# A change to a kernel

A Trainium2 kernel in raw Bass. Each change is traced through the code before it is run; then its result is given, and at the end why.

## The inputs

From the reference program:

~~~python
D_MODEL = 1024
BATCH = 1
SEQ = 256
DEPTH = 2
MEM_LEN = 256
EPS = 1e-6
SB_HEADS = 8
SB_HEAD_DIM = 64
SB_WIDTH = SB_HEADS * SB_HEAD_DIM
SB_BLOCK = 128
GLA_HEADS = 4
GLA_DK = 64
GLA_DV = 128
GLA_KW = GLA_HEADS * GLA_DK
GLA_VW = GLA_HEADS * GLA_DV
GLA_GATE_RANK = 16
GLA_GATE_TAU = 16.0
GLA_CHUNK = 64
CA_HEADS = 4
CA_HEAD_DIM = 128
CA_WIDTH = CA_HEADS * CA_HEAD_DIM
N_BRANCH = 3
IN_SPLITS = (SB_WIDTH, SB_WIDTH, SB_WIDTH, GLA_KW, GLA_KW, GLA_VW, GLA_GATE_RANK, GLA_VW, CA_WIDTH, N_BRANCH * D_MODEL)
IN_WIDTH = 3 * SB_WIDTH + 2 * GLA_KW + 2 * GLA_VW + GLA_GATE_RANK + CA_WIDTH + N_BRANCH * D_MODEL
D_FF = 2816
N_EXPERTS = 8
TOP_K = 2
D_FF_EXPERT = 3584
N_DENSE = (DEPTH + 1) // 2
N_MOE = DEPTH // 2
kernel_name = 'hybrid_sb_gla_memxattn_moe_trunk'
_drawn_inputs = setup_inputs
def setup_inputs(seed: int = 0) -> dict:
    key = jax.random.key(seed)
    ks = jax.random.split(key, 24)
    f32 = jnp.float32
    L = DEPTH
    def nrm(k, shape, fan_in):
        return jax.random.normal(k, shape, f32) * (fan_in ** -0.5)
    def gain(k, shape):
        return 1.0 + 0.1 * jax.random.normal(k, shape, f32)
    return {
        'x': jax.random.normal(ks[0], (BATCH, SEQ, D_MODEL), f32),
        'mem': jax.random.normal(ks[1], (BATCH, MEM_LEN, D_MODEL), f32),
        'mix_norm_g': gain(ks[2], (L, D_MODEL)),
        'w_in': nrm(ks[3], (L, D_MODEL, IN_WIDTH), D_MODEL),
        'sb_q_g': gain(ks[4], (L, SB_HEAD_DIM)),
        'sb_k_g': gain(ks[5], (L, SB_HEAD_DIM)),
        'gla_a_up': nrm(ks[6], (L, GLA_GATE_RANK, GLA_KW), GLA_GATE_RANK),
        'gla_a_b': 0.1 * jax.random.normal(ks[7], (L, GLA_KW), f32),
        'gla_o_g': gain(ks[8], (L, GLA_DV)),
        'ca_q_g': gain(ks[9], (L, CA_HEAD_DIM)),
        'ca_k_g': gain(ks[10], (L, CA_HEAD_DIM)),
        'mem_norm_g': gain(ks[11], (L, D_MODEL)),
        'w_mem_kv': nrm(ks[12], (L, D_MODEL, 2 * CA_WIDTH), D_MODEL),
        'w_br_sb': nrm(ks[13], (L, SB_WIDTH, D_MODEL), SB_WIDTH),
        'w_br_gla': nrm(ks[14], (L, GLA_VW, D_MODEL), GLA_VW),
        'w_br_ca': nrm(ks[15], (L, CA_WIDTH, D_MODEL), CA_WIDTH),
        'w_out': nrm(ks[16], (L, D_MODEL, D_MODEL), D_MODEL),
        'ffn_norm_g': gain(ks[17], (L, D_MODEL)),
        'ff_w_gate_up': nrm(ks[18], (N_DENSE, D_MODEL, 2 * D_FF), D_MODEL),
        'ff_w_down': nrm(ks[19], (N_DENSE, D_FF, D_MODEL), D_FF),
        'moe_w_router': nrm(ks[20], (N_MOE, D_MODEL, N_EXPERTS), D_MODEL),
        'moe_w_gate_up': nrm(ks[21], (N_MOE, N_EXPERTS, D_MODEL, 2 * D_FF_EXPERT), D_MODEL),
        'moe_w_down': nrm(ks[22], (N_MOE, N_EXPERTS, D_FF_EXPERT, D_MODEL), D_FF_EXPERT),
    }
def setup_inputs(seed=0):
    import zlib
    import numpy as np
    out = dict(_drawn_inputs(seed))
    spreads = {}
    factors = {'ca_q_g': 2.844}
    for name, (base, spread) in spreads.items():
        noise = np.random.default_rng([zlib.crc32(name.encode()), seed]).standard_normal(out[name].shape)
        drawn = base * np.exp(spread * noise) if base else spread * noise
        out[name] = __import__('jax').numpy.asarray(drawn.astype(out[name].dtype))
    for name, factor in factors.items():
        out[name] = (out[name] * factor).astype(out[name].dtype)
    return out
~~~

## The kernel

This version passes the check below. Parts that the changes do not touch are left out, as marked.

~~~python
from contextlib import ExitStack
import concourse.bass as bass
from concourse import mybir
F32 = mybir.dt.float32
F32R = mybir.dt.float32r
I32 = mybir.dt.int32
U32 = mybir.dt.uint32
ALU = mybir.AluOpType
ACT = mybir.ActivationFunctionType
AX = mybir.AxisListType
P = 128
SEQ, DM, MEM = 256, 1024, 256
NT = SEQ // P
# ... lines 14 to 17 left out
SB_HEADS, SB_DH = 8, 64
GLA_HEADS, GLA_DK, GLA_DV, GLA_CHUNK, GATE_RANK, GATE_TAU = 4, 64, 128, 64, 16, 16.0
CA_HEADS, CA_DH = 4, 128
BRANCHES = 3
D_FF, EXPERTS, D_EXP = 2816, 8, 3584
# ... lines 23 to 28 left out
RAW, SPLIT = 5, 5
# ... lines 30 to 33 left out
EXP_RAW, LOAD = 21, 3
# ... lines 35 to 41 left out
STEP = [(c, min(DM, D_EXP - c)) for c in range(0, D_EXP, DM)]
STEPS = len(STEP)
GU = [KT * 2 * w // EXP_SLAB for _, w in STEP]
DN = [w // P * DM // EXP_SLAB for _, w in STEP]
EXP_SLABS = sum(GU) + sum(DN)
SINGLE_SLOTS = 2
SINGLE = SINGLE_SLOTS * EXP_SLABS
END = EXP_SLABS - 2 * LOAD
HT = DM // P
LANE, LANES = 32, 4
OUT = DM // LANES
# ... lines 53 to 57 left out
def column(n):
    return slice(n, n + 1) if type(n) is int else bass.ds(n, 1)
def is_first(i):
    return type(i) is int and i == 0
WIDE_BLOCKS, FEW_BLOCKS = 3, 2
CAP, FEW = WIDE_BLOCKS * LANE, FEW_BLOCKS * LANE
BLOCKS_AT = (3, 2, 3, 2, 3, 3, 2)
# ... lines 65 to 67 left out
SLOTS = EXPERTS + OVER
# ... lines 69 to 86 left out
def product_table(w_in, w_mem_kv, w_br, w_out, ff_gu, ff_down):
    table = []
    def add(name, layer, kind, lhs, slabs, width, banks, taker):
# ... lines 90 to 92 left out
        p.before = [q for q in table if q.banks & banks][-3:]
# ... lines 94 to 98 left out
    def cols(name, layer, w, c, width, lhs, taker, pair=None):
# ... lines 100 to 133 left out
def trunk(nc, x_in, mem_in, mix_norm_g, w_in, sb_q_g, sb_k_g, gla_a_up, gla_a_b, gla_o_g, ca_q_g,
# ... lines 135 to 139 left out
    PRE = len(flat)
    tokens = x_in[0].rearrange("(t p) d -> p t d", p=P)
    memory_in = mem_in[0].rearrange("(t p) d -> p t d", p=P)
    result = out[0].rearrange("(t p) d -> p t d", p=P)
    with ExitStack() as ctx:
        def sb(name, shape, dt=F32):
            return ctx.enter_context(nc.sbuf_tensor(name, shape, dt))
        def sem(name):
            return ctx.enter_context(nc.semaphore(name))
        xs = sb("xs", [P, NT, DM])
# ... lines 150 to 153 left out
        half = sb("half", [P, 16])
# ... lines 155 to 165 left out
        with ExitStack() as trunk_only:
            def early(name, shape, dt=F32):
                return trunk_only.enter_context(nc.sbuf_tensor(name, shape, dt))
# ... lines 169 to 193 left out
        hs = sb("hs", [P, WIDE_BLOCKS * STEP[0][1] // LANES])
# ... lines 195 to 203 left out
        exp_slots = [exp_raw[:, n, :] for n in range(EXP_RAW)] + [exp_extra[:, :]]
# ... lines 205 to 250 left out
        slot_pos, slot_comb = sm(400, NT, SLOTS + 1), sm(432, NT, SLOTS + 1)
        before, excess, start_at = sm(464, E), sm(472, E), sm(480, E)
# ... lines 253 to 255 left out
        pa = ctx.enter_context(nc.psum_tensor("pa", [P, 4 * BW], F32))
        ps = ctx.enter_context(nc.psum_tensor("ps", [P, 4 * BW], F32))
        raw_ready = [sem(f"raw_ready{i}") for i in range(RAW)]
        hi_ready, lo_ready, slab_used = sem("hi_ready"), sem("lo_ready"), sem("slab_used")
        taken = {"act": sem("act_took"), "dve": sem("dve_took"), "rows": sem("tile_took")}
        tile_done, left_done = sem("tile_done"), sem("left_done")
        side_ready, side_free = sem("side_ready"), sem("side_free")
        first_tile = [sem("mem_tile0_loaded"), sem("mem_tile1_loaded")]
        mem_reloaded, first_gain = sem("mem_reloaded"), sem("first_gain")
        x_loaded, gain_loaded, gains_loaded = (sem(n) for n in (
            "x_loaded", "gain_loaded", "gains_loaded"))
        consts = sem("consts")
        norm_sq, norm_ms, norm_rs, norm_done = (sem(f"norm_{n}") for n in ("sq", "ms", "rs", "done"))
        turn_ready, turn_hi, turn_lo = sem("turn_ready"), sem("turn_hi"), sem("turn_lo")
        head_ms, head_rs, head_scaled, head_done = (sem(f"head_{n}") for n in (
            "ms", "rs", "scaled", "done"))
        sb_sp, sb_uu, sb_um, sb_min, sb_exp, sb_wm, sb_hi, sb_tri, sb_u_hi, sb_u_lo = (
            sem(f"sb_{n}") for n in ("softplus", "u", "u_masked", "arg", "weight", "weight_masked",
                                     "hi", "tri", "u_hi", "u_lo"))
        gla_lg, gla_la, gla_exp, gla_dec, gla_sc, gla_zero, gla_mask, gla_state, \
            gla_o, gla_scaled, gla_hi = (sem(f"gla_{n}") for n in (
                "lg", "la", "exp", "dec", "scores", "zero", "masked", "states", "o",
                "scaled", "hi"))
        ca_max, ca_exp, ca_scaled, ca_pt, ca_ptv, ca_hi = (sem(f"ca_{n}") for n in (
            "max", "exp", "scaled", "pT_act", "pT_dve", "hi"))
        branch_lo = sem("branch_lo")
        merge_step = sem("merge_step")
        ff_h, ff_hi, ff_lo = (sem(f"ff_{n}") for n in ("h", "hi", "lo"))
        act_step, dve_step, pool_step = sem("act_step"), sem("dve_step"), sem("pool_step")
        r_const, r_assign, r_gap, r_wd, r_table = (sem(f"route_{n}") for n in (
            "consts", "assigned", "gap", "weights", "table"))
        route_loaded, route_h, route_turned, route_act, route_dve, route_logit, route_pos, \
            route_count = (sem(f"route_{n}") for n in (
                "w_loaded", "h", "turned", "x_act", "x_dve", "logits", "positions", "counts"))
        sel_ready, route_sum, route_folded = sem("sel_ready"), sem("route_sum"), sem("route_folded")
        route_part, route_copied = sem("route_parts"), sem("route_copied")
        gathered, x_ready, pos_ready, selt_turned, selt_ready = (sem(n) for n in (
# ... lines 293 to 303 stand in the diff
                return 16 * (rounds * (i - SINGLE_SLOTS) + j // EXP_RAW + 1)
            known = rounds * (len(BLOCKS_AT) - SINGLE_SLOTS)
            each = sum(n < END for n in range(j % EXP_RAW, EXP_SLABS, EXP_RAW))
            return i * (16 * each) + 16 * (known + j // EXP_RAW + 1 - each * len(BLOCKS_AT))
        def place(i, j):
            n = i * EXP_SLABS + j if type(i) is int else SINGLE
            return PLACES[(n + TURN) % FIRST_RAW if n < SINGLE else j % EXP_RAW]
        def wait_slab(pe, i, j):
            if type(i) is int and i * EXP_SLABS + j < SINGLE:
                n = i * EXP_SLABS + j
                pe.wait_ge(first_ready[n % FIRST_RAW], 16 * (n // FIRST_RAW + 1))
            elif j >= END and type(i) is not int:
                pe.wait_ge(end_ready[j - END], i * 16 + 16 * (1 - len(BLOCKS_AT)))
            elif j % LOAD == 0:
                pe.wait_ge(more_ready[j % EXP_RAW // LOAD], load_ready(i, j))
# ... lines 319 to 321 left out
        def token_column(i, b):
            if is_first(i):
                return (b + 1) * BW
            return DM + (BW if type(i) is int and i == 1 else 0) + b * OUT
        def banks_before(i):
            known = min(i, len(BLOCKS_AT)) if type(i) is int else len(BLOCKS_AT)
            return sum(len(token_banks(n, b)) for n, b in enumerate(BLOCKS_AT[:known])) + (i - known)
        def lanes_wide(s):
            return STEP[s][1] // LANES
        def hidden_chunks(s):
            return lanes_wide(s) // LANE
        def gate_up(s, h, blocks):
            w = lanes_wide(s)
            return pa[:, 0:blocks * BW].rearrange("p (b c) -> p b c", c=BW)[:, :, h * w:(h + 1) * w]
        def hidden_rows(s, blocks):
            w = lanes_wide(s)
            return hs[:, 0:blocks * w].rearrange("p (b c) -> p b c", c=w)
# ... lines 339 to 351 left out
        def in_order(side_work, product, alone):
# ... lines 353 to 360 left out
            def finish(name=None):
                while waiting and (name is None or any(n == name for n, _ in waiting)):
# ... lines 363 to 424 left out
        LEFT, RIGHT = slice(0, BW), slice(BW, DM)
# ... lines 426 to 448 left out
        def _(sp):
# ... lines 450 to 456 left out
            def after_last(*turn):
                return max(s + 1 for s in range(PRE - RAW, PRE) if s % RAW in turn)
            def first_slabs():
                for j in (21, 0, 1, 2, 3, 4, 20, 5, 6, 7, 17, 18, 8, 9, 10, 13, 11, 14, 12, 15, 16, 19):
# ... lines 461 to 466 left out
                    elif j == 20:
                        sp.wait_ge(slab_used, branch1.end)
                    elif j == 5:
                        sp.wait_ge(branch_lo, BRANCHES + 3)
                    elif j == 17:
                        sp.wait_ge(slab_used, last_gate.end)
# ... lines 473 to 478 left out
                    elif j == 13:
                        sp.wait_ge(slab_used, after_last(3, 4))
                    elif j == 11:
                        sp.wait_ge(lo_ready, after_last(4))
                        sp.wait_ge(slab_used, after_last(0))
                    elif j == 14:
                        sp.wait_ge(slab_used, after_last(0, 1))
                    elif j == 12:
                        sp.wait_ge(slab_used, after_last(1, 2))
                    elif j == 15:
                        sp.wait_ge(slab_used, after_last(2, 3))
                    elif j == 16:
                        sp.wait_ge(slab_used, after_last(4))
# ... lines 492 to 495 left out
                    sp.dma_start(exp_slots[j], moe_slabs[0, n // LOAD, :, n % LOAD, :])\
                        .then_inc(first_ready[n], 16)
                    yield
            def single_slabs(e, i, js):
                for j in js:
                    sp.wait_ge(slab_used, i * EXP_SLABS + (PRE + j + 1 - FIRST_RAW))
                    sp.dma_start(exp_slots[place(i, j)], moe_slabs[bass.ds(e, 1), j // LOAD, :, j % LOAD, :]
                                 .rearrange("e p n -> (e p) n"))\
                        .then_inc(first_ready[(i * EXP_SLABS + j) % FIRST_RAW], 16)
            def expert_slabs(e, i):
                end = EXP_SLABS if type(i) is int else END
                for j in range(0, end, LOAD):
                    sp.wait_ge(slab_used, i * EXP_SLABS + (PRE + j + LOAD - EXP_RAW))
                    n, at = j % EXP_RAW, place(i, j)
                    sp.dma_start(exp_raw[:, at:at + LOAD, :].rearrange("p a n -> p (a n)"),
                                 moe_slabs[bass.ds(e, 1), j // LOAD]
                                 .rearrange("e p a n -> (e p) (a n)"))\
# ... lines 513 to 521 stand in the diff
                    sp.dma_start(xs[:, :, :], tokens).then_inc(x_loaded, 16)
                if s == 8 * RAW:
                    sp.dma_start(route_w[:, :, :], moe_router[0].rearrange("(k p) n -> p k n", p=P))\
                        .then_inc(route_loaded, 16)
                    with nc.allow_non_contiguous_dma(reason="1024 numbers, once"):
                        sp.dma_start(route_g[:, :],
                                     ffn_norm_g[LAYERS - 1].rearrange("(k p) -> p k", p=P))\
# ... lines 529 to 531 left out
                dst = raw_slot(s)[:, 0:sizes[s]]
                if len(src.shape) == 3:
                    dst = dst.rearrange("p (k n) -> p k n", k=src.shape[1])
                sp.dma_start(dst, src).then_inc(raw_ready[s % RAW], 16)
                for _ in range(EARLY.get(PRE - s, 0)):
# ... lines 537 to 539 left out
            single_slabs(0, 0, range(FIRST_RAW, EXP_SLABS))
            sp.wait_ge(r_table, 1)
            slots = sp.value_load(slot_i[0:1, 0:1], min_val=EXPERTS, max_val=SLOTS)
            e = sp.value_load(slot_i[0:1, 2:3], min_val=0, max_val=EXPERTS - 1)
            single_slabs(e, 1, range(EXP_SLABS))
            for i in range(SINGLE_SLOTS, len(BLOCKS_AT)):
                e = sp.value_load(slot_i[0:1, i + 1:i + 2], min_val=0, max_val=EXPERTS - 1)
                expert_slabs(e, i)
# ... lines 548 to 557 stand in the diff
            def link(ins):
                nonlocal steps
                steps += 1
                ins.then_inc(pool_step, 1)
                pool.wait_ge(pool_step, steps)
            gain_order = [g[l] for l in range(LAYERS) for g in (mem_norm_g, mix_norm_g, ffn_norm_g)]
# ... lines 564 to 567 left out
            def start():
                link(pool.memset(half[:, :], -0.5))
# ... lines 570 to 576 left out
            def mixer_constants():
                link(pool.memset(a_up[:, :, :], 0.0))
                for l in range(LAYERS):
                    for i, (g, n) in enumerate(((sb_q_g, SB_DH), (sb_k_g, SB_DH), (gla_o_g, GLA_DV),
# ... lines 581 to 606 left out
            def inverse_root(rstd=nrstd):
                nonlocal norms
                for t in range(NT):
                    norms += 1
                    pool.wait_ge(norm_ms, norms)
                    pool.tensor_tensor(rstd[:, t:t + 1], nms[:, t:t + 1], half[:, 0:1], ALU.pow)\
# ... lines 613 to 741 left out
        def _(act):
# ... lines 743 to 748 left out
            def split(s):
                act.wait_ge(raw_ready[s % RAW], 16 * (s // RAW + 1))
                if s >= SPLIT:
                    act.wait_ge(slab_used, s - SPLIT + 1)
                n = sizes[s]
                dst, raw = w_hi[:, s % SPLIT, 0:n], raw_slot(s)[:, 0:n]
                if n < SLAB:
                    dst, raw = stacked(s)[:, :, 0:GATE_RANK], by_rows(raw)
                act.activation(dst, raw, ACT.Copy).then_inc(hi_ready, 1)
# ... lines 758 to 779 left out
            def turned(dst, banks, t):
# ... lines 781 to 783 left out
                act.activation(dst[:, 0, :, t * P:(t + 1) * P],
                               banks[:, t * DM:(t + 1) * DM].rearrange("p (k t) -> p k t", k=KT),
                               ACT.Copy).then_inc(turn_hi, 1)
# ... lines 787 to 838 left out
            def bank(p, t):
# ... lines 840 to 843 left out
            def product(p, side, finish):
# ... lines 845 to 850 left out
                act.wait_ge(slab_used, p.end)
# ... lines 852 to 873 left out
                dst, func = {"mem_v": (cv, ACT.Copy), "sb_v": (sv, ACT.Copy),
# ... lines 875 to 901 left out
            def sb_work(l):
                for c in range(SB_HEADS // 2):
                    k = 4 * l + c
                    exp_ln_table()
                    if k == 0:
                        act.wait_ge(consts, 2)
                        for n, a in enumerate((neg_tri, neg_one)):
                            act.activation(tri[:, n, :], a[:, :], ACT.Copy).then_inc(sb_tri, 1)
# ... lines 910 to 916 left out
                    act.activation(sb_parts[:, 0], sb_u, ACT.Copy).then_inc(sb_u_hi, 1)
# ... lines 918 to 926 left out
                    act.activation(ot[0][:, 0, c, :], ps[:, 0:SEQ], ACT.Copy).then_inc(sb_hi, 1)
                    yield
            def gla_work(l):
# ... lines 930 to 957 left out
                for par in range(2):
                    src = ps[:, par * BW:(par + 1) * BW].rearrange("p (b t d) -> p t b d", b=2, t=NT)
# ... lines 960 to 968 left out
                for t in range(NT):
                    act.activation(ot[1][:, 0, :, t * P:(t + 1) * P],
                                   ps[:, t * BW:(t + 1) * BW].rearrange("p (h t) -> p h t", h=4),
                                   ACT.Copy, scale=head_gains[:, l, 2:3]).then_inc(gla_hi, 1)
                yield
            def ca_work(l):
# ... lines 975 to 990 left out
                act.activation(pT[:, 0, :, :].rearrange("p h t -> p (h t)"), ps[:, 0:2 * BW],
                               ACT.Copy).then_inc(ca_pt, 1)
# ... lines 993 to 995 left out
                act.activation(ot[0][:, 0, :, :].rearrange("p h t -> p (h t)"), ps[:, 0:2 * BW],
                               ACT.Copy).then_inc(ca_hi, 1)
                yield
            blocks = 0
            def ff_work(width, k0):
# ... lines 1001 to 1004 left out
                for t in range(NT):
                    act.activation(ht[:, 0, k0:k0 + n, t * P:(t + 1) * P],
                                   ps[:, t * BW:t * BW + width].rearrange("p (k t) -> p k t", k=n),
                                   ACT.Copy).then_inc(ff_hi, 1)
# ... lines 1009 to 1017 left out
            def route_copy(t):
                act.wait_ge(route_part, t + 1)
                act.activation(route_s[:, t, :], pa[:, t * DM:t * DM + P], ACT.Copy)\
# ... lines 1021 to 1023 left out
            square(xs, 1, True)
# ... lines 1025 to 1028 left out
            def output(n, blocks):
                act.wait_ge(slab_used, n * EXP_SLABS + PRE)
                act.activation(yf[:, 0, 0:blocks * OUT], ps[:, 0:blocks * OUT], ACT.Copy)\
                    .then_inc(y_hi, 1)
            def expert(i, blocks, blocks_ago, blocks_next):
                used = i * EXP_SLABS + PRE
                if not is_first(i):
                    output(i, blocks_ago)
                for s in range(STEPS):
                    used += GU[s]
                    act.wait_ge(slab_used, used)
# ... lines 1040 to 1043 left out
                    used += DN[s - 1] if s > 0 else 0
            expert(0, blocks_of(0), 0, blocks_of(1))
            act.wait_ge(r_table, 1)
            slots = act.value_load(slot_i[0:1, 0:1], min_val=EXPERTS, max_val=SLOTS)
            for i in range(1, len(BLOCKS_AT)):
                expert(i, blocks_of(i), blocks_of(i - 1), blocks_of(i + 1))
# ... lines 1050 to 1057 stand in the diff
            def link(ins):
                nonlocal steps
                steps += 1
                ins.then_inc(dve_step, 1)
                dve.wait_ge(dve_step, steps)
            done = 0
            def splits_until(n):
                nonlocal done
                while done < min(n, PRE):
                    s, w = done, sizes[done]
                    dve.wait_ge(hi_ready, s + 1)
                    dst, raw = w_lo[:, s % SPLIT, 0:w], raw_slot(s)[:, 0:w]
                    hi = w_hi[:, s % SPLIT, 0:w]
                    if w < SLAB:
                        dst, raw = stacked(s)[:, :, GATE_RANK:], by_rows(raw)
                        hi = stacked(s)[:, :, 0:GATE_RANK]
                    dve.tensor_tensor(dst, raw, hi.bitcast(F32), ALU.subtract)\
# ... lines 1075 to 1082 left out
            def mean_square(t):
                dve.wait_ge(norm_sq, norms + t + 1)
                dve.tensor_scalar(nms[:, t:t + 1], nms[:, t:t + 1], 1.0 / DM, EPS, ALU.mult,
                                  ALU.add).then_inc(norm_ms, 1)
            def normalise(src, t):
# ... lines 1088 to 1090 left out
                dve.scalar_tensor_tensor(out=hn[:, t, :], in0=src[:, t, :], scalar=nrstd[:, t:t + 1],
                                         in1=gain[:, :], op0=ALU.mult, op1=ALU.mult)\
# ... lines 1093 to 1096 left out
            def turned(dst, banks, t):
# ... lines 1098 to 1100 left out
                dve.tensor_tensor(
                    dst[:, 1, :, t * P:(t + 1) * P],
                    banks[:, t * DM:(t + 1) * DM].rearrange("p (k t) -> p k t", k=KT),
                    dst[:, 0, :, t * P:(t + 1) * P].bitcast(F32), ALU.subtract)\
                    .then_inc(turn_lo, 1)
                if banks is ps and t == NT - 1:
                    dve.wait_ge(turn_lo, turns)
                    dve.sem_inc(side_free, 1)
            def start():
                nonlocal norms
                for t in range(NT):
                    dve.wait_ge(first_tile[t], 16)
                    dve.wait_ge(first_gain, 16)
                    dve.tensor_tensor(start_x[t], hn[:, t, :], gain[:, :], ALU.mult)\
# ... lines 1115 to 1179 left out
            def take(p, t):
# ... lines 1181 to 1184 left out
                elif not last_out(p):
                    dve.wait_ge(slab_used, p.end)
                count = NT * (p.nth - 1) + t + 1
                if last_out(p) and t == NT - 1:
                    dve.wait_ge(left_done, 1)
                    dve.tensor_tensor(xs[:, t, LEFT], pa[:, t * DM:t * DM + BW],
                                      xs[:, t, LEFT], ALU.add).then_inc(route_sum, 1)
# ... lines 1192 to 1195 left out
                    dve.wait_ge(slab_used, p.end)
                    dve.tensor_tensor(xs[:, t, RIGHT], pa[:, t * DM + BW:(t + 1) * DM],
                                      xs[:, t, RIGHT], ALU.add).then_inc(route_sum, 1)
# ... lines 1199 to 1202 left out
                if p.name == "out" and t == NT - 1:
# ... lines 1204 to 1206 left out
                    dve.tensor_tensor(xs[:, t, RIGHT], pa[:, t * DM + BW:(t + 1) * DM],
                                      xs[:, t, RIGHT], ALU.add).then_inc(taken["rows"], 1)
# ... lines 1209 to 1218 left out
                dst = hn if b == 0 else gates
# ... lines 1220 to 1228 left out
            def product(p, side, finish):
# ... lines 1230 to 1236 left out
                dve.wait_ge(slab_used, p.end)
# ... lines 1238 to 1253 left out
            def mean_squares(n, dh, ms):
# ... lines 1255 to 1261 left out
                dve.tensor_scalar(ms[:, 0:NT * n], ms[:, 0:NT * n], 1.0 / dh, EPS, ALU.mult,
                                  ALU.add).then_inc(head_ms, 1)
            def head_work(p):
# ... lines 1265 to 1277 left out
                dst, g, c = {"sb_q": (qT, 0, SB_DH ** -0.5), "sb_k": (kT, 1, 1.0),
# ... lines 1279 to 1291 left out
            def sb_work(l):
                for c in range(SB_HEADS // 2):
# ... lines 1294 to 1297 left out
                    dve.scalar_tensor_tensor(out=sb_u, in0=z, scalar=0.0, in1=sb_e, op0=ALU.max,
                                             op1=ALU.add).then_inc(sb_uu, 1)
# ... lines 1300 to 1320 left out
            def gla_work(l):
# ... lines 1322 to 1336 left out
                for t in range(NT):
                    v = ps[:, t * BW:(t + 1) * BW].rearrange("p (a b t) -> p a b t", a=2, b=2)
                    cols = slice(t * P, (t + 1) * P)
# ... lines 1340 to 1375 left out
                dve.tensor_tensor(go, go, gr[:, :, :], ALU.mult).then_inc(gla_scaled, 1)
# ... lines 1377 to 1380 left out
                for t in range(NT):
                    cols = slice(t * P, (t + 1) * P)
# ... lines 1383 to 1391 left out
            def ca_work(l):
# ... lines 1393 to 1405 left out
                dve.tensor_tensor(probs, probs, rstd[:, 0:n].unsqueeze(2).broadcast_to([P, n, MEM]),
                                  ALU.mult).then_inc(ca_scaled, 1)
# ... lines 1408 to 1427 left out
            def ff_work(width, k0):
# ... lines 1429 to 1432 left out
                for t in range(NT):
                    cols = slice(t * P, (t + 1) * P)
# ... lines 1435 to 1466 left out
            dve.tensor_tensor(assign, pick1, pick2, ALU.add).then_inc(r_assign, 1)
# ... lines 1468 to 1487 left out
            dve.tensor_tensor(wd, wd, nrstd[:, :], ALU.mult).then_inc(r_gap, 1)
            def slot_tables():
                dve.sem_inc(added, NT)
# ... lines 1491 to 1540 left out
                for t in range(NT):
                    link(dve.tensor_tensor(mtmp, mk, pos[:, t:t + 1, :].broadcast_to(every_slot),
                                           ALU.mult))
                    link(dve.tensor_reduce(slot_pos[:, t, 0:SLOTS], mtmp, AX.X, ALU.add))
                    link(dve.tensor_tensor(slot_pos[:, t, E:SLOTS], slot_pos[:, t, E:SLOTS], base,
                                           ALU.subtract))
                    link(dve.tensor_tensor(mtmp, mk, comb[:, t:t + 1, :].broadcast_to(every_slot),
                                           ALU.mult))
                    link(dve.tensor_reduce(slot_comb[:, t, 1:1 + SLOTS], mtmp, AX.X, ALU.add))
# ... lines 1550 to 1552 left out
            def name_tokens(i):
                for t in range(NT):
                    dve.tensor_scalar(sel[:, t, :], iota_c[:, 0:CAP], slot_pos[:, t, column(i)],
                                      None, ALU.is_equal).then_inc(sel_ready, 1)
            def name_positions(i):
                dve.tensor_copy(pos_now.unsqueeze(2), slot_pos[:, :, column(i)])\
                    .then_inc(pos_ready, 1)
            by_lane = ps[:, :].rearrange("p (g t c) -> p g t c", g=LANES, t=NT)
            xs_lane = xs[:, :, :].rearrange("p t (g c) -> p t g c", g=LANES)
            def add_slot(i):
                dve.wait_ge(scattered, i)
                for t in range(NT):
                    dve.scalar_tensor_tensor(out=xs_lane[:, t], in0=by_lane[:, :, t, :],
                                             scalar=slot_comb[:, t, column(i)],
                                             in1=xs_lane[:, t], op0=ALU.mult, op1=ALU.add)\
                        .then_inc(added, 1)
# ... lines 1569 to 1577 left out
            def output_lo(n, blocks):
                dve.wait_ge(y_hi, n)
                dve.tensor_tensor(yf[:, 1, 0:blocks * OUT], ps[:, 0:blocks * OUT],
                                  yf[:, 0, 0:blocks * OUT].bitcast(F32), ALU.subtract)\
                    .then_inc(y_ready, 1)
            def expert(i, blocks, blocks_ago, blocks_next):
                used = i * EXP_SLABS + PRE
                if not is_first(i):
                    output_lo(i, blocks_ago)
                for s in range(STEPS):
# ... lines 1588 to 1590 left out
                    dve.wait_ge(slab_used, used)
                    dve.wait_ge(e_silu, i * STEPS + (s + 1))
                    dve.tensor_tensor(hidden_rows(s, blocks), gate_up(s, 1, blocks),
                                      hidden_rows(s, blocks), ALU.mult).then_inc(e_h, 1)
                    dve.wait_ge(e_h, i * STEPS + (s + 1))
                    n = blocks * lanes_wide(s)
                    dve.transpose(hf[:, s % 2, 0:n], hs[:, 0:n]).then_inc(e_turned, 1)
# ... lines 1598 to 1601 left out
                    used += DN[s - 1] if s > 0 else 0
                turn_tokens(i + 1, blocks_next)
            expert(0, blocks_of(0), 0, blocks_of(1))
            dve.wait_ge(r_table, 1)
            slots = dve.value_load(slot_i[0:1, 0:1], min_val=EXPERTS, max_val=SLOTS)
            for i in range(1, len(BLOCKS_AT)):
# ... lines 1608 to 1621 stand in the diff
            def enter():
                nonlocal frees
                if frees:
                    pe.wait_ge(side_free, frees)
                frees += 1
            lhs_of = {"xt0": xt0, "xt1": xt1, "ot0": ot[0], "ot1": ot[1], "ht": ht}
            norms = turns = ffs = 0
            def turn_tokens(normed, banks, t, first=False):
                nonlocal norms, turns
                if banks is ps and t == 0:
# ... lines 1632 to 1635 left out
                src = start_x[t] if first else hn[:, t, :]
                for k in range(KT):
                    ins = pe.transpose(banks[:, t * DM + k * P:t * DM + (k + 1) * P],
                                       src[:, k * P:(k + 1) * P], ident[:, :])
                ins.then_inc(turn_ready, 1)
                turns += 1
            def idle_turns(n, bank):
                for _ in range(n):
                    pe.matmul(pa[:, bank * BW:bank * BW + P], ident[:, :], ident[:, :], start=True,
# ... lines 1645 to 1709 left out
            def product(p, side, finish):
# ... lines 1711 to 1730 left out
                def multiply(n, tiles):
# ... lines 1732 to 1743 left out
                    for kk in range(per):
                        k = n * per + kk
                        for t in tiles:
                            hi, lo = (lhs[:, h, k, t * P:(t + 1) * P] for h in range(2))
                            for c in range(0, p.width, BW):
                                w = min(BW, p.width - c)
                                at = kk * p.width + c
                                if p.kind == "cols":
                                    dst = pa[:, (b + t) * BW:(b + t) * BW + w]
                                else:
                                    dst = pa[:, t * DM + c:t * DM + c + w]
# ... lines 1755 to 1757 left out
                def multiply_halves(group, t):
                    for c in range(2):
                        for i, n in enumerate(group):
# ... lines 1761 to 1766 left out
                            if c == 1:
                                ins.then_inc(slab_used, 1)
# ... lines 1769 to 1774 left out
                for g, group in enumerate(p.groups):
                    if g not in p.by_tile:
                        if g == 0:
                            ready(range(NT))
                        multiply(group[0], range(NT)).then_inc(slab_used, 1)
                        side()
                        continue
                    for t in range(NT):
# ... lines 1783 to 1789 left out
                        for i, n in enumerate(group):
                            ins = multiply(n, [t])
                            last = n == group[-1]
                            if t == NT - 1:
                                ins.then_inc(slab_used, 1)
# ... lines 1795 to 1865 left out
            def gla_work(l):
                enter()
                pe.wait_ge(taken["act"], nth_of("gla_r", l))
                for t in range(NT):
                    dst = ps[:, t * 256:(t + 1) * 256]
# ... lines 1871 to 1895 left out
                for b in range(2):
                    for t in range(NT):
                        for h in range(2):
                            r = slice(h * GLA_DK, (h + 1) * GLA_DK)
                            cols = slice(t * P, (t + 1) * P)
# ... lines 1901 to 2017 left out
            mm(pa[:, BW:BW + NT * E], utri[:, :], assign.rearrange("p t e -> p (t e)"), True, False)
            mm(pa[:, BW + E:BW + 2 * E], ones[:, :], assign[:, 0, :], False, True)\
                .then_inc(route_pos, 1)
            mm(pa[:, 3 * BW:3 * BW + E], ones[:, :], assign[:, 0, :], True, False)
            mm(pa[:, 3 * BW:3 * BW + E], ones[:, :], assign[:, 1, :], False, True)\
                .then_inc(route_count, 1)
            idle_passes(1, 2)
            def gather(n, blocks):
                ends = [part[-1] for part in token_banks(n, blocks)]
                for b in range(blocks):
                    at = token_column(n, b)
                    for t in range(NT):
                        if b == 0:
                            pe.wait_ge(sel_ready, n * NT + (t + 1))
                        for g in range(LANES):
                            ins = mm(lane(ps, g)[:, at:at + OUT],
                                     sel[:, t, b * LANE:(b + 1) * LANE],
                                     hn[:, t, g * OUT:(g + 1) * OUT],
# ... lines 2036 to 2039 left out
            def scatter_slot(n, blocks):
                pe.wait_ge(selt_ready, n)
                pe.wait_ge(y_ready, n)
                for t in range(NT):
                    for b in range(blocks):
                        for part in range(2):
                            for g in range(LANES):
                                c = g * BW + t * OUT
                                ins = mm(ps[:, c:c + OUT],
                                         lane(selT, g)[:, b, t * P:(t + 1) * P],
                                         lane(yf, g)[:, part, b * OUT:(b + 1) * OUT],
                                         b == 0 and part == 0 and t == 0,
                                         b == blocks - 1 and part == 1)
                ins.then_inc(scattered, 1)
            def scatter_last(t, bank):
                for b in range(FEW_BLOCKS):
                    for g in range(LANES):
                        ins = mm(bank[:, g * BW:g * BW + OUT],
                                 lane(selT, g)[:, b, t * P:(t + 1) * P].bitcast(F32),
                                 lane(hs, g)[:, b * OUT:(b + 1) * OUT], b == 0,
                                 b == FEW_BLOCKS - 1)
                return ins
            def turn_choice(i):
                if not is_first(i):
                    pe.wait_ge(added, i * NT + NT)
                pe.wait_ge(pos_ready, i + 1)
# ... lines 2066 to 2069 left out
            def expert(i, blocks, blocks_ago, blocks_next):
                j = 0
                def gate_and_up(s, part):
# ... lines 2073 to 2076 left out
                    for q in part:
                        wait_slab(pe, i, j)
                        for kk in range(n):
                            k = q * n + kk
                            for b in range(blocks):
                                for m, bank in enumerate(banks):
                                    if s == 0 and k == 0 and b == bank[0]:
                                        pe.wait_ge(x_ready, banks_before(i) + (m + 1))
                                for g in range(LANES):
                                    c = kk * LANES * w + g * w
                                    ins = mm(lane(pa, g)[:, b * BW:b * BW + w],
                                             xf[:, (b * KT + k) * LANE:(b * KT + k + 1) * LANE],
                                             exp_slots[place(i, j)][:, c:c + w],
                                             k == 0, k == KT - 1)
                        ins.then_inc(slab_used, 1)
                        j += 1
                def down(s, part):
                    nonlocal j
                    pe.wait_ge(e_turned, i * STEPS + (s + 1))
                    chunks = hidden_chunks(s)
                    n = EXP_SLAB // DM
                    for q in part:
# ... lines 2099 to 2104 stand in the diff
                                    ins = mm(lane(ps, g)[:, b * OUT:(b + 1) * OUT],
                                             hf[:, s % 2, (b * chunks + k) * LANE:
                                                (b * chunks + k + 1) * LANE],
                                             exp_slots[place(i, j)][:, c:c + OUT],
                                             s == 0 and k == 0 and b * OUT % BW == 0,
                                             s == STEPS - 1 and k == HT_END - 1)
                        ins.then_inc(slab_used, 1)
# ... lines 2112 to 2134 left out
            expert(0, blocks_of(0), 0, blocks_of(1))
            pe.wait_ge(r_table, 1)
            slots = pe.value_load(slot_i[0:1, 0:1], min_val=EXPERTS, max_val=SLOTS)
            for i in range(1, len(BLOCKS_AT)):
                expert(i, blocks_of(i), blocks_of(i - 1), blocks_of(i + 1))
            with pe.Fori(len(BLOCKS_AT), slots) as i:
                expert(i, FEW_BLOCKS, FEW_BLOCKS, FEW_BLOCKS)
# ... lines 2142 to 2147 stand in the diff
        "ca_q_g", "ca_k_g", "mem_norm_g", "w_mem_kv", "w_br_sb", "w_br_gla", "w_br_ca", "w_out",
        "ffn_norm_g", "ff_w_gate_up", "ff_w_down", "moe_w_router"]
def expert_slabs_in_order(gate_up, down):
    import numpy as np
    slabs = np.empty((EXPERTS, EXP_SLABS, P, EXP_SLAB), gate_up.dtype)
    j = 0
    def put(rows):
# ... lines 2155 to 2159 left out
    def gate_and_up(s):
        c, w = STEP[s]
        both = gate_up.reshape(EXPERTS, LANES, KT, LANE, 2, D_EXP)[:, :, :, :, :, c:c + w]
        both = both.transpose(0, 2, 1, 3, 4, 5)
        both = both.reshape(EXPERTS, KT, P, 2, LANES, w // LANES).transpose(0, 1, 2, 4, 3, 5)
        put(both.reshape(EXPERTS, KT, P, 2 * w))
    def rows_of_down(s):
        c, w = STEP[s]
        rows = down[:, c:c + w].reshape(EXPERTS, LANES, w // P, LANE, DM)
# ... lines 2169 to 2174 left out
    slabs = slabs.reshape(EXPERTS, EXP_SLABS // LOAD, LOAD, P, EXP_SLAB)
    return np.ascontiguousarray(slabs.transpose(0, 1, 3, 2, 4))
def kernel(**inputs):
# ... lines 2178 to 2183 left out
    for name in _INS + ["moe_slabs"]:
        if name == "moe_slabs":
# ... lines 2186 to 2195 left out
~~~

## The check

Each version is built for the chip and then run in the instruction-level simulator with its race detector on. The run must end, and the outputs must be finite and agree with the reference within bounds. A version can fail by a data race, a semaphore race, a deadlock, NaN or inf, wrong values, a read of memory that it has not written, or a refusal by the build. The simulator fills memory that was never written with NaN and refuses most reads of bytes that still belong to an earlier tile.

## Change 1, to the kernel above

~~~diff
--- before.py
+++ after.py
@@ -293,11 +293,13 @@
             "gathered", "x_ready", "pos_ready", "selt_turned", "selt_ready"))
         e_silu, e_h, e_turned, y_ready, scattered, added = (sem(n) for n in (
             "e_silu", "e_h", "e_turned", "y_ready", "scattered", "added"))
-        y_hi, last_y = sem("y_hi"), sem("last_y")
+        y_hi, last_y, last_y_right = sem("y_hi"), sem("last_y"), sem("last_y_right")
+        last_added = sem("last_added")
         stored, tail_scattered = sem("stored"), sem("tail_scattered")
         first_ready = [sem(f"first_ready{i}") for i in range(FIRST_RAW)]
         more_ready = [sem(f"more_ready{i}") for i in range(EXP_RAW // LOAD)]
         end_ready = [sem(f"end_ready{i}") for i in range(EXP_SLABS - END)]
+        last_half_ready = sem("last_half_ready")
         def load_ready(i, j):
             rounds = EXP_SLABS // EXP_RAW
             if type(i) is int and i < len(BLOCKS_AT):
@@ -513,9 +515,13 @@
                         .then_inc(more_ready[n // LOAD], 16)
                 for j in range(end, EXP_SLABS):
                     sp.wait_ge(slab_used, i * EXP_SLABS + (PRE + j + 1 - EXP_RAW))
-                    sp.dma_start(exp_slots[place(i, j)], moe_slabs[bass.ds(e, 1), j // LOAD, :, j % LOAD, :]
-                                 .rearrange("e p n -> (e p) n"))\
-                        .then_inc(end_ready[j - END], 16)
+                    src = moe_slabs[bass.ds(e, 1), j // LOAD, :, j % LOAD, :].rearrange("e p n -> (e p) n")
+                    dst = exp_slots[place(i, j)]
+                    if j < EXP_SLABS - 1:
+                        sp.dma_start(dst, src).then_inc(end_ready[j - END], 16)
+                        continue
+                    sp.dma_start(dst[:, 0:DM], src[:, 0:DM]).then_inc(end_ready[j - END], 16)
+                    sp.dma_start(dst[:, DM:], src[:, DM:]).then_inc(last_half_ready, 16)
             first = first_slabs()
             for s, src in enumerate(flat):
                 if s == 2:
@@ -548,10 +554,11 @@
             with sp.Fori(len(BLOCKS_AT), slots) as i:
                 e = sp.value_load(slot_i[0:1, bass.ds(i + 1, 1)], min_val=0, max_val=EXPERTS - 1)
                 expert_slabs(e, i)
-            for t in range(NT):
-                sp.wait_ge(added, slots * NT + (t + 1))
-                sp.dma_start(result[:, t, :], xs[:, t, :]).then_inc(stored, 16)
-            sp.wait_ge(stored, NT * 16)
+            for n in range(2 * NT):
+                t, half = n // 2, (LEFT, RIGHT)[n % 2]
+                sp.wait_ge(last_added, n + 1)
+                sp.dma_start(result[:, t, half], xs[:, t, half]).then_inc(stored, 16)
+            sp.wait_ge(stored, 2 * NT * 16)
         @block.gpsimd
         def _(pool):
             steps = 0
@@ -1050,8 +1057,7 @@
             with act.Fori(len(BLOCKS_AT), slots) as i:
                 expert(i, FEW_BLOCKS, FEW_BLOCKS, FEW_BLOCKS)
             act.wait_ge(slab_used, slots * EXP_SLABS + PRE)
-            act.activation(hs[:, 0:FEW_BLOCKS * OUT], ps[:, 0:FEW_BLOCKS * OUT], ACT.Copy)\
-                .then_inc(last_y, 1)
+            act.activation(hs[:, 0:OUT], ps[:, 0:OUT], ACT.Copy).then_inc(last_y, 1)
         @block.vector
         def _(dve):
             steps = 0
@@ -1608,14 +1614,19 @@
                 expert(i, blocks_of(i), blocks_of(i - 1), blocks_of(i + 1))
             with dve.Fori(len(BLOCKS_AT), slots) as i:
                 expert(i, FEW_BLOCKS, FEW_BLOCKS, FEW_BLOCKS)
+            dve.wait_ge(slab_used, slots * EXP_SLABS + PRE)
+            dve.tensor_copy(hs[:, OUT:FEW_BLOCKS * OUT], ps[:, OUT:FEW_BLOCKS * OUT])\
+                .then_inc(last_y_right, 1)
             for t, bank in enumerate((ps, pa)):
                 dve.wait_ge(tail_scattered, t + 1)
-                dve.scalar_tensor_tensor(out=xs_lane[:, t],
-                                         in0=bank[:, :].rearrange("p (g c) -> p g c", g=LANES)
-                                         [:, :, 0:OUT],
-                                         scalar=slot_comb[:, t, column(slots)],
-                                         in1=xs_lane[:, t], op0=ALU.mult, op1=ALU.add)\
-                    .then_inc(added, 1)
+                for h in range(2):
+                    lanes = slice(2 * h, 2 * h + 2)
+                    dve.scalar_tensor_tensor(out=xs_lane[:, t, lanes],
+                                             in0=bank[:, :].rearrange("p (g c) -> p g c", g=LANES)
+                                             [:, lanes, 0:OUT],
+                                             scalar=slot_comb[:, t, column(slots)],
+                                             in1=xs_lane[:, t, lanes], op0=ALU.mult, op1=ALU.add)\
+                        .then_inc(last_added, 1)
         @block.tensor
         def _(pe):
             frees = 0
@@ -2099,6 +2110,8 @@
                         wait_slab(pe, i, j)
                         for kk in range(n):
                             k = q * n + kk
+                            if kk == 1 and j == EXP_SLABS - 1 and type(i) is not int:
+                                pe.wait_ge(last_half_ready, i * 16 + 16 * (1 - len(BLOCKS_AT)))
                             for b in range(blocks):
                                 for g in range(LANES):
                                     c = kk * DM + g * OUT
@@ -2142,6 +2155,7 @@
             pe.wait_ge(x_ready, banks_before(slots + 1))
             pe.wait_ge(selt_ready, slots)
             pe.wait_ge(last_y, 1)
+            pe.wait_ge(last_y_right, 1)
             for t, bank in enumerate((ps, pa)):
                 scatter_last(t, bank).then_inc(tail_scattered, 1)
 _INS = ["x", "mem", "mix_norm_g", "w_in", "sb_q_g", "sb_k_g", "gla_a_up", "gla_a_b", "gla_o_g",
~~~

### Trace

**1. The diff by hunk.**
- Semaphores: adds `last_y_right`, `last_added`, `last_half_ready`.
- SP `expert_slabs`: the last slab of a looped slot becomes two DMAs, columns `0:DM` on `end_ready[...]` and `DM:` on `last_half_ready`.
- SP tail: four stores of `xs[:, t, half]` gated by `last_added`; `stored` must reach 64.
- ACT tail: copies only `ps[:, 0:OUT]` into `hs[:, 0:OUT]`.
- DVE tail: new wait on `slab_used`, new copy of `ps[:, OUT:2*OUT]` into `hs`; each tail add is split by lane pairs.
- PE `down`: extra wait at `kk == 1` of the last slab. PE tail: extra wait on `last_y_right`.

**2. Slab geometry.** STEP widths are 1024, 1024, 1024, 512. `EXP_SLAB` is not printed. The total is 3.5·16384 + 3.5·8192 = 86016 columns. With 2048 columns per slab, EXP_SLABS is 42 = 2·EXP_RAW, END is 36, and 21 raw slots take 172032 bytes per partition. 4096 columns would need 344064 bytes, which SBUF does not hold. The new `dst[:, DM:]` also presumes two DM-wide rows. Then `n = EXP_SLAB // DM` = 2, and `c = kk * DM + g * OUT` puts kk=0 in columns 0..1023 and kk=1 in 1024..2047. The two DMAs match the two kk trips.

**3. `last_half_ready` values.** Static slots call `expert_slabs` with an int `i`, so `end = EXP_SLABS` and the new branch is not reached. The first looped trip, i=7, makes 16; PE waits for 7·16 + 16·(1−7) = 16. At i=8 both are 32. `slots` is at least 8, so trip i=7 exists. The last trip, i=slots−1, needs 16·(slots−6), which is what has been sent.

Can the next trip's DMA fill the count early? SP first waits `slab_used >= i*EXP_SLABS + (PRE + j + 1 - EXP_RAW)`; for j=41 that is slab 20 of slot i, after PE has used slab 41 of slot i−1, which follows PE's own wait for that half. One DMA per semaphore is in flight, so an intermediate count from another DMA cannot satisfy the wait.

Does the overwritten slot still have a reader? The same `slab_used` wait covers slab j−21, and it precedes both DMAs in SP's program. That closes reuse.

**4. The mid-slab wait on PE.** The first half is covered by `wait_slab` with `end_ready[5]`, 16 per trip. The extra wait stands before the kk=1 matmuls. The DMA does not depend on anything PE does after this wait, so no cycle forms.

**5. Store tail.** Lane g of `xs_lane` covers columns 256g..256g+255. Lanes 0:2 are 0..511, and 2:4 are 512..1023. `LEFT = slice(0, BW)` and `RIGHT = slice(BW, DM)` agree when BW is 512; step 7 settles BW. DVE increments in the order (t=0,left), (0,right), (1,left), (1,right), and SP waits 1, 2, 3, 4 in that order. VectorE is strict FIFO, and each increment sits on the producing instruction. The local name `half` in the SP function hides the SBUF tensor only there; the printed reader of that tensor is in the pool function.

Does anyone need the two `added` increments now gone? The printed tail reader was SP, replaced here. `turn_choice` waits (i+1)·NT; a value above slots·NT would have waited for tail adds that themselves follow PE's tail, which the earlier working version excludes. `sem_inc(added, NT)` and the slot adds provide the rest.

**6. `hs` writers and readers.** ACT writes columns 0:256, DVE 256:512. Both wait `slab_used >= slots * EXP_SLABS + PRE`, the last `down` slab. PE passed `e_turned` for the final step before that slab, so the transposes out of `hs` have finished. `scatter_last` reads blocks 0 and 1 of `hs` after `last_y` and `last_y_right`. The bytes are disjoint and all written. `tensor_copy` from PSUM F32 to SBUF F32 is legal on VectorE. PE's overwrite of `ps` also follows both waits, so no write-after-read hazard remains there.

**7. Who reads `ps` at the same moment?** `pa` and `ps` are each `[P, 4 * BW]`, and two DM-wide tiles sit in `pa[:, t*DM:(t+1)*DM]`, so 4·BW is 2048 and BW is 512: one 2 KiB bank. OUT is 256. ACT's `ps[:, 0:OUT]` is bytes 0..1023 of bank 0 of `ps`; DVE's `ps[:, OUT:FEW_BLOCKS * OUT]` is bytes 1024..2047 of the same bank, on the same 128 partitions.

Does any line order them? ACT waits only on the final `slab_used` and then increments `last_y`. DVE waits on the same `slab_used` value, with no wait on `last_y`; ACT has no wait on `last_y_right`. The one increment that completes the last down slab releases both. Each reads 256 columns, so the two can overlap for most of their length. DVE's preceding `turn_tokens` could delay it, but nothing forces that delay past ACT's read.

Disjoint columns do not help: the Trainium skill's PSUM page states that ScalarE-read with VectorE-read on one bank and 32-partition quadrant raises `PSUM_COLLISION`, also at disjoint columns of the bank, and colliding reads return wrong data.

Before the change, ACT alone read all 512 columns here. Elsewhere `output_lo` waits `y_hi` after ACT's read of the same columns, so that shared bank is taken in turn.

**8. The rest of the tail.** While DVE adds from `ps` for t=0, PE may write `pa` for t=1: separate banks. The split adds read lane banks 0,1 and then 2,3 after `tail_scattered`, behind the whole `scatter_last`. Nothing further opens there.

**9. Weighing.** Semaphore counts, bytes, stores and shapes close. One fault stands: two unordered reads of `ps` bank 0 by ACT and DVE, released by the same semaphore value. The likely result is a reported PSUM bank conflict. The remaining uncertainty is whether the check reports two reads of one bank; without such a report the values would come out right and the version would pass.

Verdict before the run: it fails with a data race (chance of passing: 27 in 100).

### Result

The version failed with a data race.

~~~text
PsumBankConflict: PSUM bank conflict (core 0): Activation READ(ps) and the earlier DVE READ(ps) both use PSUM bank 4, partitions 0-31, and nothing orders them: the earlier instruction is DVE instruction #669 and engine Activation is only synchronized with DVE instructions through #667.
Prior Instruction I-4685 : DVE TensorCopy wait:S[slab_used]>=R[DVE_tmp_4682] out=[dt.float32@hs_set+256:[[768, 128], [1, 256]]] in=[dt.float32@ps_set+256:[[2048, 128], [1, 256]]]  update:S[last_y_right]++1
Current Instruction I-3037 : ACT Activation wait:S[slab_used]>=R[Activation_tmp_3034] out=[dt.float32@hs_set:[[768, 128], [1, 256]]] in=[dt.float32@ps_set:[[2048, 128], [1, 256]], 0, 1, 0] func=ActivationFunctionType.Copy  update:S[last_y]++1
~~~

## Trying a fix

Step 7 found this fault. Bank 4 is the first bank of `ps`: Activation I-3037 reads columns 0:256 and DVE I-4685 columns 256:512, both released by `slab_used`. The DVE copy needs a wait on `last_y`, since both halves share that bank.

~~~diff
--- before.py
+++ after.py
@@ -1616,4 +1616,5 @@
                 expert(i, FEW_BLOCKS, FEW_BLOCKS, FEW_BLOCKS)
             dve.wait_ge(slab_used, slots * EXP_SLABS + PRE)
+            dve.wait_ge(last_y, 1)
             dve.tensor_copy(hs[:, OUT:FEW_BLOCKS * OUT], ps[:, OUT:FEW_BLOCKS * OUT])\
                 .then_inc(last_y_right, 1)
~~~

ACT increments `last_y` once, on completion of its read, so the DVE read of the bank now follows it. ACT's copy waits only on `slab_used`, which needs nothing from the DVE tail, so no cycle forms. PE still waits on both copies before it overwrites `ps`. The split copy, load and stores stay. The remaining risk is a fault in the split slab or store semaphores that the bank conflict hid; their printed counts close. Chance of passing: 90 in 100.

The patched version passed the check.

The run confirms that the wait clears the conflict; the version was not run on a chip. It cures the fault and keeps every line of the change, but gives up the overlap of the two tail copies. "The DVE copy needs a wait on `last_y`" is too narrow: ACT waiting on `last_y_right` would also order the reads. The split slab and stores passed together with the rest.

## Why change 1 failed

The rule comes from the Trainium skill's PSUM page: two engines may not access one bank in the same quadrant at once, reads against reads included, even at disjoint columns. Before the change ACT's single tail copy was the bank's only reader between the last `down` slab and `scatter_last`. A chip would likely be harmed, since that page measured the collision with wrong data in the colliding reads. This kernel on a chip: not run.

The trace in hindsight. The forecast before the run of change 1 was right, for the right cause. Step 7 decided it.

Step 3 is false in its last count: "needs 16·(slots−6)". With i = slots−1, `i * 16 + 16 * (1 - len(BLOCKS_AT))` gives 16·(slots−7), and the trips 7 to slots−1 send exactly that, so the conclusion holds.

Step 5's clearance of the `added` waits rested on inference, since the callers of `turn_choice` are left out. The first result settles step 9's doubt: the check does report two reads of one bank.

To carry over. When PSUM work, reads included, is divided between two engines, check whether the pieces share a bank and quadrant; if they do, the accesses must be ordered, directly or through another engine, even at disjoint columns.
